# A change to a kernel

A Trainium2 kernel in Tile. Each change is traced through the code before it is run; then its result is given, and at the end why.

## The inputs

From the reference program:

~~~python
D_MODEL = 1024
BATCH = 1
SEQ = 256
DEPTH = 2
GRID_W = 64
CTX_LEN = 256
HEAD_DIM = 64
Q_BLOCK = 128
ROPE_THETA = 10000.0
EPS = 1e-6
N_EVEN = (DEPTH + 1) // 2
N_ODD = DEPTH // 2
A_WIDTH = D_MODEL // 2
A_GROUPS = A_WIDTH // HEAD_DIM
CHUNK = 128
B_HEADS = D_MODEL // (4 * HEAD_DIM)
B_WIDTH = B_HEADS * 2 * HEAD_DIM
E_SPLITS = (A_WIDTH, 2 * A_WIDTH, 2 * A_WIDTH + B_WIDTH, 2 * A_WIDTH + 2 * B_WIDTH)
E_IN = 2 * A_WIDTH + 3 * B_WIDTH
C_HEADS = (D_MODEL // 2) // HEAD_DIM
C_KV_HEADS = 2
C_GROUP = C_HEADS // C_KV_HEADS
C_WIDTH = C_HEADS * HEAD_DIM
C_KV_WIDTH = C_KV_HEADS * HEAD_DIM
D_WIDTH = D_MODEL // 2
D_BLOCKS = D_WIDTH // HEAD_DIM
CONV_W = 4
LRU_C = 8.0
O_SPLITS = (C_WIDTH, C_WIDTH + C_KV_WIDTH, C_WIDTH + 2 * C_KV_WIDTH, C_WIDTH + 2 * C_KV_WIDTH + D_WIDTH)
O_IN = C_WIDTH + 2 * C_KV_WIDTH + 2 * D_WIDTH
FFN_DIM = 2816
N_EXPERTS = 8
TOP_K = 2
kernel_name = 'hybrid_diffusion_gmlp_diffattn_gqa_rglru_moe'
~~~

The reference program's inputs, by name, type and shape:

~~~text
x: float32 [1, 256, 1024]
c: float32 [1, 1024]
ctx: float32 [1, 256, 1024]
c_ctx: float32 [1024]
w_mod: float32 [2, 1024, 6144]
b_mod: float32 [2, 6144]
norm_mix_g: float32 [2, 1024]
norm_ffn_g: float32 [2, 1024]
w_out: float32 [2, 1024, 1024]
e_w_in: float32 [1, 1024, 2560]
a_norm_g: float32 [1, 512]
a_ws: float32 [1, 8, 128, 128]
a_bs: float32 [1, 8, 128]
b_qnorm_g: float32 [1, 64]
b_knorm_g: float32 [1, 64]
b_lq1: float32 [1, 64]
b_lk1: float32 [1, 64]
b_lq2: float32 [1, 64]
b_lk2: float32 [1, 64]
b_subln_g: float32 [1, 128]
ffn_w1: float32 [1, 1024, 2816]
ffn_w3: float32 [1, 1024, 2816]
ffn_w2: float32 [1, 2816, 1024]
o_w_in: float32 [1, 1024, 1792]
c_qnorm_g: float32 [1, 64]
c_knorm_g: float32 [1, 64]
d_conv_w: float32 [1, 4, 512]
d_conv_b: float32 [1, 512]
d_wa: float32 [1, 2, 8, 64, 64]
d_ba: float32 [1, 2, 512]
d_wx: float32 [1, 2, 8, 64, 64]
d_bx: float32 [1, 2, 512]
d_lambda: float32 [1, 2, 512]
router_w: float32 [1, 1024, 8]
router_b: float32 [1, 8]
moe_w1: float32 [1, 8, 1024, 2816]
moe_w3: float32 [1, 8, 1024, 2816]
moe_w2: float32 [1, 8, 2816, 1024]
~~~

## The kernel

This version passes the check below. Parts that the changes do not touch are left out, as marked.

~~~python
import math
from collections import deque
from contextlib import ExitStack, nullcontext
import numpy as np
import concourse.bacc as bacc
import concourse.bass as bass
import concourse.tile as tile
from concourse import mybir
from concourse.bass_utils import run_bass_kernel_spmd
F32 = mybir.dt.float32
F32R = mybir.dt.float32r
I32 = mybir.dt.int32
# ... lines 13 to 17 left out
D = 1024
T = 256
FF = 2816
# ... lines 21 to 27 left out
CAPS = tuple(32 * g for g in GROUPS)
BUNDLES = (
    (((0, 0),) * 4,),
    (tuple((1, g) for g in range(4)), ((1, 4), (2, 0), (2, 1), (2, 2))),
    (((5, 0), (5, 1), (6, 0), (6, 1)),),
    (((3, 0), (3, 1), (3, 2), (4, 0)), ((4, 1), (4, 2), (7, 0), (7, 1))),
)
# ... lines 35 to 40 stand in the diff
    c[:, C_ID:C_ID + 128] = np.eye(128)
    c[:, C_TRI:C_TRI + 128] = np.triu(np.ones((128, 128)), 1)
    c[:, C_IOTA:C_IOTA + 128] = np.arange(128)
    c[:, C_IOTA2:C_IOTA2 + 128] = np.arange(128) % 32
    half = 16
    freqs = np.float32(10000.0) ** (-np.arange(half, dtype=np.float32) / np.float32(half))
    t = np.arange(T)
    cos = np.zeros((T, 64), np.float32)
    sin = np.zeros((T, 64), np.float32)
    for a, pos in enumerate((t // GRID_W, t % GRID_W)):
        ang = pos.astype(np.float32)[:, None] * freqs[None, :]
        for b, sgn in enumerate((1.0, -1.0)):
# ... lines 53 to 68 left out
def layout(inputs):
    a = {n: np.ascontiguousarray(np.asarray(v)) for n, v in inputs.items()}
    wr = a["router_w"][0].reshape(8, 128, NE).transpose(1, 0, 2).reshape(128, 64)
    vec = np.concatenate([a[n].reshape(-1, 128).T for n, _ in SMALL] + [wr], axis=1)
    brow = np.zeros((32, 512), np.float32)
    for q, (l, s) in enumerate(DEFERRED):
        for half in range(2):
            brow[q * 4 + half * 2:q * 4 + half * 2 + 2] = a["b_mod"][l, s * 1024 + half * 512:s * 1024 + half * 512 + 512]
    gone = [n for n, _ in SMALL if n != "norm_ffn_g"] + ["router_w"]
    return {**{n: v for n, v in a.items() if n not in gone}, "vec": np.ascontiguousarray(vec), "brow": brow, "cst": shape_constants()}
FILL = dict(
    k0=((0, 6),), v0=((0, 8),), va0=((0, 7),), ua0=((0, 9), (0, 4), (0, 5)), out0=(),
    ffn=((), ((0, 10),), ((0, 11),), ((1, 0), (1, 4)), ((1, 2), (1, 5)), ((1, 1), (1, 6)), ((1, 3), (1, 7)), ((1, 8), (1, 9)), ((1, 10), (1, 11))),
)
VEC = ((0, 9),)
DEFERRED = ((0, 2), (0, 5), (1, 2), (1, 3), (1, 4), (1, 5))
class Net:
    def __init__(self, tc, I, out):
        self.tc, self.nc, self.I, self.out = tc, tc.nc, I, out
        self.es = ExitStack()
# ... lines 89 to 94 stand in the diff
    def spawn(self, gen, delay=0):
        task = [delay, gen]
        self.tasks.append(task)
        if delay <= 0:
            self.advance(task)
    def advance(self, task):
        try:
# ... lines 102 to 104 left out
    def pump(self, n=1):
        for _ in range(n):
            for task in list(self.tasks):
                task[0] -= 1
                if task[0] <= 0:
                    self.advance(task)
    def drain(self):
        while self.tasks:
            self.pump()
    def pool(self, name, bufs=1, **k):
        return self.tc.tile_pool(name=name, bufs=bufs, reuse_waits="tile", **k)
    def ps(self, name="ps"):
        return self.pp.tile([128, 512], F32, tag="ps", name=name)
    def row(self, name="row", dt=F32):
        return self.rp.tile([128, 512], dt, tag="row", name=name)
    def split(self, hi, lo, src):
        a = self.nc.scalar.activation(hi, src, AF.Copy)
        return a.ins, self.nc.vector.tensor_tensor(lo, src, hi, op=ALU.subtract).ins
    def extra_weights(self, pool, raw, split, last=None):
        if pool is None:
            self.ring = deque(x for x in self.ring if x[0] is self.wp)
            self.xw = None
        else:
            self.ring.extendleft([(pool, "raw", raw)] * raw)
            self.xw = (pool, raw, split)
        self.xend = 1 << 30 if last is None else 1 + max(i for i, w in enumerate(self.plan) if w["key"] == last)
    def wtile(self, kind, dt):
        if kind == "raw":
            pool, tag, bufs = self.ring[0]
            self.ring.rotate(-1)
            return pool.tile([128, 2048], dt, tag=tag, name="raw", bufs=bufs)
        more = 0 if self.xw is None else self.xw[2]
# ... lines 137 to 151 stand in the diff
                for p0, p1, src in w["parts"]:
                    self.load = self.nc.sync.dma_start(w["raw"][p0:p1], src() if callable(src) else src)
            if w["split"] and splits > 0:
                splits -= 1
                if w["hl"] is None:
                    a, b = w["shape"]
                    hi, lo = (self.wtile(k, F32R)[:, 0:a * b].rearrange("p (a b) -> p a b", a=a) for k in ("whi", "wlo"))
                    nc, raw = self.nc, w["raw"]
                    nc.scalar.activation(hi, raw, AF.Copy)
                    n = 0 if self.share is None else int(self.share * b) // 32 * 32
                    nc.vector.tensor_tensor(lo[:, :, n:], raw[:, :, n:], hi[:, :, n:], op=ALU.subtract)
                    if n:
                        nc.gpsimd.tensor_tensor(lo[:, :, :n], raw[:, :, :n], hi[:, :, :n], op=ALU.subtract)
                    w["hl"] = (hi, lo)
    def W(self, key):
        w = self.plan[self.pos]
        assert w["key"] == key, (w["key"], key)
        self.ahead(None, 1 if w["split"] else 0)
        self.pos += 1
        self.last = w["raw"]
        return w["hl"] if w["split"] else w["raw"]
    def mm3(self, o, lh, ll, rh, rl, start, stop):
        mm = self.nc.tensor.matmul
        mm(o, lh, rh, start=start, stop=False)
        mm(o, lh, rl, start=False, stop=False)
        mm(o, ll, rh, start=False, stop=stop)
    def powm(self, out, ss, n):
        g = self.nc.gpsimd
        g.tensor_scalar(out, ss, 1.0 / n, EPS, op0=ALU.mult, op1=ALU.add)
        g.tensor_tensor(out, out, self.mhalf[:, 0:out.shape[-1]] if len(out.shape) == 2 else self.mhalf, op=ALU.pow)
    def setup(self):
        nc, I, es = self.nc, self.I, self.es
        self.cp = es.enter_context(self.pool("const"))
        self.xp = es.enter_context(self.pool("xres"))
        self.wp = es.enter_context(self.pool("weights"))
        self.ring.extend([(self.wp, "raw", 3)] * 3)
        self.mp = es.enter_context(self.pool("small", bufs=2))
        self.dp = es.enter_context(self.pool("dram", space=bass.MemoryType.DRAM))
        self.pp = es.enter_context(self.pool("psum", bufs=8, space=PSUM))
        cp = self.cp
        vec = cp.tile([128, I["vec"].shape[1]], F32, name="vec")
        nc.sync.dma_start(vec, I["vec"])
        self.ahead(2, 0)
# ... lines 195 to 198 left out
        X = self.xp.tile([128, 4, D], F32, name="X")
        self.X = X
        for b in range(4):
            nc.sync.dma_start(X[:, b], I["ctx" if b > 1 else "x"][0, (b % 2) * 128:(b % 2 + 1) * 128])
# ... lines 203 to 210 left out
        self.hs = ExitStack()
# ... lines 212 to 267 left out
        nc, I, cp, cst = self.nc, self.I, self.cp, self.cst
# ... lines 269 to 295 left out
    def plan_mod(self, *chunks):
        for l, ci in chunks:
            for h in range(2):
                src = self.I["w_mod"][l, h * 512:(h + 1) * 512, ci * 512:(ci + 1) * 512]
                self.plan_w(("mod", l, ci, h), src.rearrange("(k p) f -> p k f", p=128), (4, 512), False)
    def mod_chunk(self, l, ci, delay=1):
        nc, I = self.nc, self.I
        s, half = ci // 2, ci % 2
        ps = self.ps("pmod")
        for h in range(2):
            raw = self.W(("mod", l, ci, h))
            for k in range(4):
                nc.tensor.matmul(ps[k * 32:k * 32 + 32], self.cv[:, h * 4 + k], raw[:, k], start=h == 0, stop=h == 1,
                                 tile_position=(0, 32 * k))
        if (l, s) in DEFERRED:
            hi, lo = self.row("mrh", F32R), self.row("mrl", F32R)
# ... lines 312 to 339 left out
    def mod_vec(self, p, l, ci, delay):
        v = self.nc.vector
        s, half = ci // 2, ci % 2
        acc = [p.tile([128, 512], F32, tag="macc", name="macc", bufs=4) for _ in range(1 if l == 1 and s > 1 else 2)]
        for h in range(2):
            raw = self.W(("mod", l, ci, h))
# ... lines 346 to 353 left out
    def mod_sum(self, l, s, half, acc):
        nc = self.nc
        if (l, s) in DEFERRED:
            pr = self.ps("pmr")
            i = 32 - 2 * (DEFERRED.index((l, s)) * 2 + half)
            for j, a in enumerate(acc):
                hi, lo = self.row("mrh", F32R), self.row("mrl", F32R)
# ... lines 361 to 383 left out
    def mod_wide(self, pool, l, s, js=(0,), out=None, col=None):
# ... lines 385 to 389 left out
        for j in js:
            G = pool.tile([128, D], F32, tag="ga", name="ga", bufs=len(js)) if out is None else out
            src = d.rearrange("(a j) f -> j a f", j=2)[j]
            nc.sync.dma_start(G.rearrange("p (a f) -> p a f", a=2), src.partition_broadcast(128))
            Gs.append(G)
        if col is not None:
            src = d.rearrange("(a j) (k p) -> j p a k", j=2, p=128)[0]
# ... lines 397 to 399 left out
    def rms(self, b, scratch):
        nc = self.nc
        ss = self.mp.tile([128, 2], F32, tag="ss", name="ss", bufs=8)
        rs = self.mp.tile([128, 1], F32, tag="rs", name="rs", bufs=8)
# ... lines 404 to 408 left out
    def rstd(self, b, out):
        rs = self.rms(b, out)
        for i, o in enumerate(out):
            self.nc.vector.tensor_scalar(o, self.X[:, b, i * 512:(i + 1) * 512], rs, None, op0=ALU.mult)
    def norm_T(self, l, which, b, xn, k4):
# ... lines 414 to 422 left out
        for i in range(4):
            cs = slice(i * 128, (i + 1) * 128)
# ... lines 425 to 431 left out
        hi, lo = (h[:, ks, b * 128:(b + 1) * 128] for h in self.hT)
        nc.vector.tensor_copy(hi, t3)
        nc.vector.tensor_tensor(lo, t3, hi, op=ALU.subtract)
    def norm_block(self, l, which, b, ready=None):
# ... lines 436 to 442 left out
    def until(self, cond):
        while not cond():
            self.pump()
# ... lines 446 to 449 left out
    def rows_half(self, key, h, ps, blocks, n, w=None):
        nk = 2048 // n
        hi, lo = self.W((key, h)) if w is None else w
# ... lines 453 to 462 left out
        ps = [self.ps() for _ in blocks]
# ... lines 464 to 480 left out
    def head_norm_rope(self, ps, nh, tabs, b, perm=False):
        nc = self.nc
        W = nh * 64
        t1, qn = self.row("t1")[:, 0:W], self.row("qn")[:, 0:W]
        ss = self.mp.tile([128, 8], F32, tag="hss", name="hss", bufs=4)[:, 0:nh]
        rs = self.mp.tile([128, 8], F32, tag="hrs", name="hrs", bufs=4)[:, 0:nh]
        v3 = lambda a: a.rearrange("p (h d) -> p h d", d=64)
        nc.scalar.activation(t1, ps, AF.Square)
        nc.vector.tensor_reduce(ss, v3(t1), axis=AX.X, op=ALU.add)
# ... lines 490 to 513 left out
        nc.scalar.activation(out, ps, AF.Copy, scale=0.5)
# ... lines 515 to 520 left out
        self.nc.vector.tensor_tensor(lo, ps, hi, op=ALU.subtract)
# ... lines 522 to 528 left out
        order = [h * 4 + k for h in halves for k in range(4)]
# ... lines 530 to 535 left out
        def mm(kk, b, ps, w):
            bs = slice(b * 128, (b + 1) * 128)
            self.mm3(ps, yT[0][:, kk, bs], yT[1][:, kk, bs], w[0][:, kk % 4], w[1][:, kk % 4], kk == order[0], kk == order[-1])
        y_tile(order[0])
        y_tile(order[1])
        ps = [self.ps() for _ in blocks]
        for i, kk in enumerate(order):
# ... lines 543 to 575 left out
        Ps, ss = [], []
# ... lines 577 to 593 left out
        PT = self.row("PT")
# ... lines 595 to 608 left out
        nc.vector.tensor_tensor(v3(yb), v3(po), r4.unsqueeze(2).broadcast_to([128, 4, 128]), op=ALU.mult)
        nc.gpsimd.tensor_tensor(v3(yb), v3(yb), self.sub.unsqueeze(1).broadcast_to([128, 4, 128]), op=ALU.mult)
    def startup(self, mp):
        nc = self.nc
        X4 = range(4)
        with self.pool("start") as p:
# ... lines 615 to 653 left out
            self.drain()
# ... lines 655 to 658 left out
            self.drain()
# ... lines 660 to 665 left out
    def layer0_mixer(self):
        nc, I = self.nc, self.I
# ... lines 668 to 671 left out
        ps = self.startup(p)
        with self.pool("mix0b") as p:
# ... lines 674 to 705 left out
                    po = self.ps("po")
# ... lines 707 to 715 left out
                ss = self.mp.tile([128, 1], F32, tag="ss", name="ss", bufs=8)
                rs = self.mp.tile([128, 1], F32, tag="rs", name="rs", bufs=8)
# ... lines 718 to 749 left out
            self.drain()
# ... lines 751 to 765 left out
    def plan_ffn(self):
        I = self.I
        last = FF // 256 - 1
# ... lines 769 to 790 left out
                po = {(f, m): self.ps("ph") for f in range(2) for m in range(2)} if c == 0 else {}
# ... lines 792 to 800 left out
                                po[f, m] = self.ps("ph")
# ... lines 802 to 814 left out
            def down(cs, gs):
                ws = [self.W(("ffn_w2", c)) for c in cs]
                steps = [(g, w, f) for g, w in zip(gs, ws) for f in range(2)]
                for b2 in range(2):
                    py = {(b, n): self.ps("py") for b in (0, 1) for n in (0, 1)}
                    for i, ((gh, gl), w, f) in enumerate(steps):
                        for b in range(2):
                            bs = slice((b2 * 2 + b) * 128, (b2 * 2 + b + 1) * 128)
                            for n in range(2):
                                ns = slice(n * 512, (n + 1) * 512)
                                self.mm3(py[b, n], gh[:, f, bs], gl[:, f, bs], w[0][:, f, ns], w[1][:, f, ns], i == 0, i == len(steps) - 1)
                            self.pump()
                        if b2 == 0 and i == 0:
                            self.ahead()
                    for (b, n), o in py.items():
                        ns = slice(n * 512, (n + 1) * 512)
                        y, x = Y[:, b2 * 2 + b, ns], self.X[:, b2 * 2 + b, ns]
                        if cs[0] == 0:
                            nc.vector.tensor_copy(y, o)
                        elif cs[-1] < last:
                            nc.vector.tensor_tensor(y, y, o, op=ALU.add)
                        else:
                            t = self.row("res")
                            nc.vector.tensor_tensor(t, o, G[b2][:, ns], op=ALU.mult)
                            nc.vector.tensor_tensor(x, x, t, op=ALU.add)
                            if n == 1:
                                self.spawn(self.norm_block(1, 0, b2 * 2 + b, self.ready))
# ... lines 842 to 857 left out
        for m, dst in enumerate((rs, ivs)):
# ... lines 859 to 876 left out
    def lru(self, R, rs, ivs, As, gate, yr):
        nc = self.nc
        for group in LRU_GROUPS:
# ... lines 880 to 883 left out
            for t in group:
                for d, (r, iv, a) in enumerate(zip(rs, ivs, As)):
# ... lines 886 to 888 left out
                    xa, xb, init = a[:, t, 0:256], iv[:, t, 0:256], hc[:, 255:256]
                    if d:
                        va, vb = va[:, ::-1], vb[:, ::-1]
                        xa, xb = xa[:, ::-1], xb[:, ::-1]
# ... lines 893 to 901 left out
    def attend1(self, b, g, po, S, qT, kT, v, yr):
# ... lines 903 to 913 left out
        for n in range(2):
# ... lines 915 to 917 left out
            PT = self.row("PT")
# ... lines 919 to 934 left out
        for nm, c0 in (("q", 0), ("kv", 512), ("xr", 1280), ("g", 768)):
# ... lines 936 to 941 left out
    def layer1_mixer(self, p, yr):
        nc, I = self.nc, self.I
# ... lines 944 to 948 left out
        ready = self.ready
        with ExitStack() as es:
# ... lines 951 to 960 left out
            R = lp.tile([128, 4, 2, 512], F32, name="R")
            rs = [R[:, :, d] for d in range(2)]
# ... lines 963 to 985 left out
            def kv_proj():
                hi, lo = self.W(("kv", 0))
# ... lines 988 to 1000 left out
            def attention():
                while not all((n, b) in ready for n in "qk" for b in range(2 if n == "q" else 4)):
                    yield 1
                for b in range(2):
                    po = self.ps("po")
# ... lines 1006 to 1016 left out
            def xr_proj():
                for c in range(2):
                    hi, lo = self.W(("xr", c))
                    for f in range(2):
                        t = c * 2 + f
                        cs = slice(f * 128, (f + 1) * 128)
# ... lines 1023 to 1036 left out
            def gate_proj():
                for c in range(2):
                    hi, lo = self.W(("g", c))
                    for f in range(2):
                        cs = slice(f * 128, (f + 1) * 128)
# ... lines 1042 to 1056 left out
            self.drain()
    def moe_consts(self, p):
        nc, v = self.nc, self.nc.vector
        AB = p.tile([128, 2, 8], F32, name="AB")
        self.BA = p.tile([128, 2, D], F32, tag="xt", name="BA", bufs=1)
        for i in range(2):
            self.mod_wide(None, 1, 3 + i, out=self.BA[:, i], col=AB[:, i])
        for half in range(2):
            gr = self.row("gr")
            cs = slice(half * 512, (half + 1) * 512)
# ... lines 1067 to 1079 left out
        self.ss = p.tile([128, 2, 2], F32, name="ssr")
# ... lines 1081 to 1096 left out
    def moe_norm(self, b, c):
        nc, v = self.nc, self.nc.vector
        cs = slice(c * 512, (c + 1) * 512)
# ... lines 1100 to 1102 left out
        if c:
            rs = self.mp.tile([128, 1], F32, tag="rs", name="rs", bufs=8)
            nc.gpsimd.tensor_tensor(rs, self.ss[:, b, 0:1], self.ss[:, b, 1:2], op=ALU.add)
            self.powm(rs, rs, D)
# ... lines 1107 to 1110 left out
        xT = self.row("xT")
        nc.scalar.activation(xT, pt, AF.Copy)
        (v if c else nc.gpsimd).tensor_tensor(hr[:, cs], x[:, cs], A2[:, cs], op=ALU.mult)
# ... lines 1114 to 1116 left out
        elif b == 0:
# ... lines 1118 to 1123 left out
        if c:
            v.scalar_tensor_tensor(self.lg[:, b], pl, rs, self.lb, op0=ALU.mult, op1=ALU.add)
            rank = self.rt.tile([128, 1, 8], F32, name=f"rank{b}")
            self.ranks(self.rt, rank, self.lg[:, b:b + 1], 8)
            last = v.tensor_scalar(self.V[:, 4 + b], rank[:, 0], 1.5, None, op0=ALU.is_lt)
            with self.tc.issue_after(last.ins):
                for h in range(2):
                    hs = slice(h * 512, (h + 1) * 512)
                    v.scalar_tensor_tensor(hr[:, hs], hr[:, hs], rs, B2[:, hs], op0=ALU.mult, op1=ALU.add)
    def route(self, p, t, first):
# ... lines 1134 to 1146 left out
        self.slot = p.tile([128, 2, 8], F32, name="slot")
        S = p.tile([128, 8, 8], F32, name="S")
        def slots(r, src):
            v.scalar_tensor_tensor(self.slot[:, :, r], src[:, 2:4, r], 1.0, src[:, 4:6, r], op0=ALU.add, op1=ALU.mult)
            v.tensor_scalar(self.slot[:, :, r], self.slot[:, :, r], -1.0, None, op0=ALU.add)
        slots(slice(0, 1), V)
        first()
        self.pump(2)
        rk = t.tile([128, 1, 7], F32, name="rk")
        self.ranks(t, rk, V[:, 1:2, 1:8], 7)
        R = t.tile([128, 7, 7], F32, name="R")
        v.tensor_tensor(R, rk.broadcast_to([128, 7, 7]), cst[:, C_E:C_E + 7].unsqueeze(2).broadcast_to([128, 7, 7]), op=ALU.is_equal)
        def order(n, dst, src):
            VR = self.row("VR")[:, 0:n * 49].rearrange("p (n a b) -> p n a b", n=n, a=7)
            v.tensor_tensor(VR, src[:, :, 1:8].unsqueeze(2).broadcast_to([128, n, 7, 7]), R.unsqueeze(1).broadcast_to([128, n, 7, 7]), op=ALU.mult)
            v.tensor_copy(dst[:, :, 0:1], src[:, :, 0:1])
            v.tensor_reduce(dst[:, :, 1:8], VR, axis=AX.X, op=ALU.add)
        order(6, S[:, 0:6], V)
        over = t.tile([128, 8], F32, name="over")
        v.tensor_tensor(over, S[:, 1], cst[:, C_CAP:C_CAP + 8], op=ALU.is_gt)
        ints = p.tile([128, 17], I32, name="ints")
        v.tensor_copy(ints[:, 0:8], S[:, 0])
        self.eidx = [0] + [nc.values_load(ints[0:1, r:r + 1], engines=(SP,), min_val=0, max_val=NE - 1) for r in range(1, 8)]
        v.tensor_copy(ints[:, 8:16], over)
        v.tensor_reduce(over[:, 0:1], over, axis=AX.X, op=ALU.max)
        v.tensor_copy(ints[:, 16:17], over[:, 0:1])
        self.ints = ints
        slots(slice(1, 8), S)
        mx = t.tile([128, 2], F32, name="mx")
        b8 = lambda a: a.unsqueeze(2).broadcast_to([128, 2, 8])
        v.tensor_reduce(mx, lg, axis=AX.X, op=ALU.max)
# ... lines 1178 to 1180 left out
        v.tensor_reduce(mx, lg, axis=AX.X, op=ALU.add)
        v.reciprocal(mx, mx)
        v.tensor_tensor(gate, lg, b8(mx), op=ALU.mult)
        order(2, S[:, 6:8], gate)
        self.gate_s = S[:, 6:8]
    def dispatch(self, p, quad, X, out):
        nc, v = self.nc, self.nc.vector
        alone = quad[0] == quad[1]
        P = p.tile([128, 2, 128], F32R, tag="P1h", name="P1h", bufs=2)
        runs = []
        for s, (r, g) in enumerate(quad):
            if runs and runs[-1][0] == r:
                runs[-1][3] += 32
            else:
                runs.append([r, 32 * g, 32 * s, 32])
        with self.tc.issue_after(self.after) if self.after is not None else nullcontext():
# ... lines 1197 to 1202 left out
        for m in range(2):
            pg = self.ps("pg")
            for i, (src, b) in enumerate(((self.hh, 0), (self.hl, 0), (self.hh, 1), (self.hl, 1))):
                nc.tensor.matmul(pg, P[:, b], src[:, b, m * 512:(m + 1) * 512], start=i == 0, stop=i == 3)
            g = self.row("g")
            if m:
                v.tensor_copy(g, pg)
            else:
                nc.scalar.activation(g, pg, AF.Copy)
            rows.append(g)
        yield 1
        for m in range(2):
# ... lines 1215 to 1233 stand in the diff
        else:
            for s, (r, _) in enumerate(quad):
                ss = slice(s * 32, s * 32 + 32)
                after = v.tensor_copy(gs[ss], pt[ss, 256 + r:257 + r])
        if self.after is None:
            self.after = after.ins
        out.append((X, PT, gs))
    def moe_src(self, nm, r, rows, cols):
        def src():
            w = self.I[nm][0, 0:1] if r == 0 else self.I[nm][0, bass.ds(self.eidx[r], 1)]
# ... lines 1244 to 1251 stand in the diff
            yield "up", t, 0
# ... lines 1253 to 1339 stand in the diff
                    else:
                        nc.scalar.activation(dst, src, AF.Copy)
# ... lines 1342 to 1417 stand in the diff
            for b in range(2):
                nc.scalar.activation(self.hh[:, b], self.X[:, 2 + b], AF.Copy)
                for h in range(2):
                    hs = slice(h * 512, (h + 1) * 512)
                    last = (nc.vector if b else nc.gpsimd).tensor_tensor(self.hl[:, b, hs], self.X[:, 2 + b, hs], self.hh[:, b, hs].bitcast(F32), op=ALU.subtract)
            zero = []
            def gate2():
# ... lines 1425 to 1439 stand in the diff
                for r in range(NE):
                    over = nc.values_load(self.ints[0:1, 8 + r:9 + r], min_val=0, max_val=1)
# ... lines 1442 to 1449 stand in the diff
        for m in range(2):
            for b in range(2):
                cs = slice(m * 512, (m + 1) * 512)
                self.nc.sync.dma_start(self.out[0, b * 128:(b + 1) * 128, cs], self.X[:, b, cs])
    def build(self):
        nc, I = self.nc, self.I
        w = I["e_w_in"][0]
        self.plan_mod((0, 0))
        self.plan_rows("q0", w[:, 1024:1536], 512)
        q1 = self.plan.pop()
        self.plan_mod((0, 2), (0, 1), (0, 3))
        self.plan.append(q1)
        for nm, c0 in (("k0", 1536), ("v0", 2048), ("va0", 512), ("ua0", 0)):
            self.plan_rows(nm, w[:, c0:c0 + 512], 512)
            self.plan_mod(*FILL[nm])
        self.plan_out(0, (1, 0))
        self.plan_mod(*FILL["out0"])
# ... lines 1467 to 1473 stand in the diff
            ya, yb = self.layer0_mixer()
            self.layer0_out(ya, yb)
        self.ffn0()
        with self.pool("yr", bufs=4) as yp:
            yr = [yp.tile([128, 512], F32, tag="row", name="yr") for _ in range(4)]
            self.share = None
            with self.pool("mix1") as p:
                self.layer1_mixer(p, yr)
            with self.pool("moea") as p, self.pool("ga1") as gp, self.pool("moew") as wx:
                self.pa = p
                self.rows.close()
                self.rp = self.rows.enter_context(self.pool("rows1", bufs=7, side="right"))
                with self.pool("yT1", side="right") as yp1:
                    yT = [yp1.tile([128, 8, 256], F32R, name="y1" + s) for s in "hl"]
# ... lines 1488 to 1491 left out
                    def y_tile(t):
# ... lines 1493 to 1497 left out
                        else:
                            self.split(yT[0][:, t], yT[1][:, t], yr[t // 2][:, (t % 2) * 256:(t % 2 + 1) * 256])
                    self.out_proj(1, y_tile, yT, range(2), (1, 0), G, lambda b, c: self.spawn(self.moe_norm(b, c)))
                    self.drain()
# ... lines 1502 to 1507 left out
def kernel(**inputs):
    arrs = layout(inputs)
    nc = bacc.Bacc("TRN2", target_bir_lowering=False, num_devices=1)
    I = {n: nc.dram_tensor(f"in_{n}_dram", a.shape, mybir.dt.from_np(a.dtype), kind="ExternalInput").ap() for n, a in arrs.items()}
    out = nc.dram_tensor("out_0_dram", (1, T, D), F32, kind="ExternalOutput").ap()
    with tile.TileContext(nc) as tc:
        model(tc, I, out)
    r = run_bass_kernel_spmd(nc, [{f"in_{n}_dram": a for n, a in arrs.items()}], core_ids=[0])
    return np.asarray(r.results[0]["out_0_dram"])
~~~

## The check

Each version is built for the chip and then run in the instruction-level simulator with its race detector on. The run must end, and the outputs must be finite and agree with the reference within bounds. A version can fail by a data race, a semaphore race, a deadlock, NaN or inf, wrong values, a read of memory that it has not written, or a refusal by the build. The simulator fills memory that was never written with NaN and refuses most reads of bytes that still belong to an earlier tile. Tile gives a tile its slot at its first write; tiles of one tag take their slots in the order in which the code first writes them, while other ready work may be reordered; a deadlock over slots is found when the kernel is built.

## Change 1, to the kernel above

~~~diff
--- before.py
+++ after.py
@@ -35,6 +35,7 @@
 LEFT = (7, 3, 5, 3, 1, 2, 1, 1)
 EXTRA = 6
 CHUNKS = ((0, 1024), (1024, 1024), (2048, 768))
+ORDER = (0, 0, 1, 2, 0, 1, 2, 1, 2, 3, 3, 3)
 LRU_GROUPS = ((0, 1), (2, 3))
 def shape_constants():
     c = np.zeros((128, C_N), np.float32)
@@ -89,6 +90,7 @@
         self.cnt = {}
         self.xw = None
         self.ring = deque()
+        self.eidx = None
         self.share = self.after = None
         self.tasks = []
         self.plan, self.pos = [], 0
@@ -137,15 +139,17 @@
         i = self.cnt[kind] = self.cnt.get(kind, -1) + 1
         own = i % (2 + more) < 2
         return (self.wp if own else self.xw[0]).tile([128, 2048], dt, tag=kind, name=kind, bufs=2 if own else more)
-    def plan_w(self, key, src, shape, split=True):
+    def plan_w(self, key, src, shape, split=True, late=False):
         parts = src if isinstance(src, list) else [(0, 128, src)]
-        self.plan.append(dict(key=key, parts=parts, shape=shape, split=split, raw=None, hl=None))
+        self.plan.append(dict(key=key, parts=parts, shape=shape, split=split, late=late, raw=None, hl=None))
     def ahead(self, raws=None, splits=None):
         more = self.xw or (None, 0, 0)
         raws = len(self.ring) if raws is None else raws
         splits = 1 + more[2] if splits is None else splits
         end = self.pos + raws if self.xw is None else min(self.pos + raws, self.xend)
         for w in self.plan[self.pos:end]:
+            if w["late"] and self.eidx is None:
+                break
             if w["raw"] is None:
                 a, b = w["shape"]
                 w["raw"] = self.wtile("raw", F32)[:, 0:a * b].rearrange("p (a b) -> p a b", a=a)
@@ -1215,19 +1219,20 @@
             pg = self.ps("pgt")
             for k in range(4):
                 nc.tensor.transpose(pg[:, k * 128:(k + 1) * 128], rows[m][:, k * 128:(k + 1) * 128], self.ident)
-            dst = X[:, m * 4:m * 4 + 4].rearrange("p k t -> p (k t)")
+            dst = X[:, m * 4:m * 4 + 4]
+            src = pg.rearrange("p (k t) -> p k t", k=4)[:, :, 0:dst.shape[2]]
             if m:
-                v.tensor_copy(dst, pg)
+                v.tensor_copy(dst, src)
             else:
-                nc.scalar.activation(dst, pg, AF.Copy)
+                nc.scalar.activation(dst, src, AF.Copy)
         yield 1
         pt = self.ps("ptd")
         for b in range(2):
             nc.tensor.transpose(pt[:, b * 128:(b + 1) * 128], P[:, b].bitcast(F32), self.ident)
         for b in range(2):
             nc.tensor.matmul(pt[:, 256:264], P[:, b].bitcast(F32), self.gate_s[:, b], start=b == 0, stop=b == 1)
-        PT = p.tile([128, 2, 128], F32, tag="PT1h", name="PT1h", bufs=4)
-        gs = p.tile([128, 1], F32, tag="gs", name="gs", bufs=4)
+        PT = p.tile([128, 2, 128], F32R, tag="PT1h", name="PT1h", bufs=6)
+        gs = p.tile([128, 1], F32, tag="gs", name="gs", bufs=6)
         v.tensor_copy(PT, pt[:, 0:256].rearrange("p (b t) -> p b t", b=2))
         if len(runs) == 1:
             after = v.tensor_copy(gs, pt[:, 256 + runs[0][0]:257 + runs[0][0]])
@@ -1244,8 +1249,10 @@
             return w[:, rows, cols].rearrange("o (k p) f -> p (o k) f", p=128)
         return src
     @staticmethod
-    def moe_phases(bundles):
-        n = len(bundles) * len(CHUNKS)
+    def moe_steps(order):
+        return [(b, order[:i].count(b)) for i, b in enumerate(order)]
+    @staticmethod
+    def moe_phases(n):
         yield "up", 0, 0
         yield "up", 0, 1
         for t in range(1, n):
@@ -1253,87 +1260,96 @@
             yield "down", t - 1, 0
             yield "up", t, 1
         yield "down", n - 1, 0
-    def plan_moe(self, tag, bundles):
-        for kind, t, m in self.moe_phases(bundles):
-            bundle = bundles[t // len(CHUNKS)]
-            c0, n = CHUNKS[t % len(CHUNKS)]
-            rs = sorted({r for quad in bundle for r, _ in quad})
+    @staticmethod
+    def experts_of(bundle):
+        return sorted({r for quad in bundle for r, _ in quad})
+    def plan_moe(self, tag, bundles, order):
+        steps = self.moe_steps(order)
+        for kind, t, m in self.moe_phases(len(steps)):
+            bundle = bundles[steps[t][0]]
+            c0, n = CHUNKS[steps[t][1]]
             for i in range(4 if kind == "up" else n // 256):
-                for r in rs:
+                for r in self.experts_of(bundle):
                     if kind == "up":
                         src = self.moe_src(("moe_w1", "moe_w3")[m], r, slice(i * 256, (i + 1) * 256), slice(c0, c0 + n))
-                        self.plan_w((tag, kind, t, m, i, r), src, (2, n), False)
+                        self.plan_w((tag, kind, t, m, i, r), src, (2, n), False, r > 0)
                     else:
                         src = self.moe_src("moe_w2", r, slice(c0 + i * 256, c0 + (i + 1) * 256), slice(0, D))
-                        self.plan_w((tag, kind, t, m, i, r), src, (2, D), False)
-    def experts(self, p, tag, bundles, started=None):
+                        self.plan_w((tag, kind, t, m, i, r), src, (2, D), False, r > 0)
+    def experts(self, p, tag, bundles, order, started=None):
         nc, v = self.nc, self.nc.vector
         mm = nc.tensor.matmul
-        nch = len(CHUNKS)
+        steps = self.moe_steps(order)
         ready = {0: started} if started is not None else {}
         acc, st = {}, {}
+        def is_alone(quad):
+            return quad[0] == quad[1]
         def start(b):
-            if b in ready or b >= len(bundles):
-                return
             ready[b] = []
             n = len(bundles[b])
             X = self.pa.tile([128, n, 8, 128], F32, tag="xt" if n > 1 else "xq", name="xt", bufs=1)
             for q, quad in enumerate(bundles[b]):
                 self.spawn(self.dispatch(p, quad, X[:, q], ready[b]))
-        def products(quad, outs, lhs, w, n, first, last):
-            if quad[0] == quad[1]:
-                for s in range(n // 256):
-                    ss = slice(s * 32, s * 32 + 32)
-                    mm(outs[0][ss, 0:256], lhs[:, ss], w[quad[0][0]][:, s * 256:(s + 1) * 256], start=first, stop=last, tile_position=(0, s * 32))
+        def parts(quad, n):
+            if is_alone(quad):
+                return [slice(0, 256)]
+            m = min(n // 2, 512)
+            return [slice(c, c + m) for c in range(0, n, m)]
+        def places(quad, n):
+            return n // 8 if is_alone(quad) else 128
+        def product(bundle, quad, out, lhs, w, cs, first, last):
+            n = cs.stop - cs.start
+            if len(self.experts_of(bundle)) == 1:
+                mm(out[:, 0:n], lhs, w[quad[0][0]][:, cs], start=first, stop=last)
                 return
-            for h in range(len(outs)):
-                cs = slice(h * 512, min(n, h * 512 + 512))
-                if quad[0][0] == quad[3][0]:
-                    mm(outs[h][:, 0:cs.stop - cs.start], lhs, w[quad[0][0]][:, cs], start=first, stop=last)
-                    continue
-                for s, (r, _) in enumerate(quad):
-                    ss = slice(s * 32, s * 32 + 32)
-                    mm(outs[h][ss, 0:cs.stop - cs.start], lhs[:, ss], w[r][:, cs], start=first, stop=last, tile_position=(0, s * 32))
-        def parts(quad, n):
-            return [256] if quad[0] == quad[1] else [min(512, n - c) for c in range(0, n, 512)]
-        def places(quad, n):
-            return n // 8 if quad[0] == quad[1] else 128
-        def experts_of(bundle):
-            return sorted({r for quad in bundle for r, _ in quad})
+            for s, (r, _) in enumerate(quad):
+                ss = slice(s * 32, s * 32 + 32)
+                mm(out[ss, 0:n], lhs[:, ss], w[r][:, cs], start=first, stop=last, tile_position=(0, s * 32))
+        def product_alone(out, lhs, w, n, first, last):
+            for s in range(n // 256):
+                mm(out[s * 32:s * 32 + 32, 0:256], lhs, w[:, s * 256:(s + 1) * 256], start=first, stop=last, tile_position=(0, s * 32))
         def up(t, m):
-            b, (c0, n) = t // nch, CHUNKS[t % nch]
+            b, c = steps[t]
+            n = CHUNKS[c][1]
             bundle = bundles[b]
             ph = [[self.ps("ph") for _ in parts(quad, n)] for quad in bundle]
             for i in range(4):
-                w = {r: self.W((tag, "up", t, m, i, r)) for r in experts_of(bundle)}
+                w = {r: self.W((tag, "up", t, m, i, r)) for r in self.experts_of(bundle)}
                 for k in range(2):
                     kk = i * 2 + k
+                    wk = {r: x[:, k] for r, x in w.items()}
                     for q, quad in enumerate(bundle):
-                        products(quad, ph[q], ready[b][q][0][:, kk], {r: x[:, k] for r, x in w.items()}, n, kk == 0, kk == 7)
+                        lhs = ready[b][q][0][:, kk]
+                        if is_alone(quad):
+                            product_alone(ph[q][0], lhs, wk[quad[0][0]], n, kk == 0, kk == 7)
+                        else:
+                            for h, cs in enumerate(parts(quad, n)):
+                                product(bundle, quad, ph[q][h], lhs, wk, cs, kk == 0, kk == 7)
                         self.pump()
                 self.ahead()
             if m == 0:
                 st[t] = [[p.tile([128, 512], F32, tag="silu", name="silu", bufs=4) for _ in x] for x in ph]
             for q, quad in enumerate(bundle):
-                for h, wd in enumerate(parts(quad, n)):
-                    ps = slice(0, places(quad, n))
+                for h, cs in enumerate(parts(quad, n)):
+                    ps, wd = slice(0, places(quad, n)), cs.stop - cs.start
                     s, o = st[t][q][h][ps, 0:wd], ph[q][h][ps, 0:wd]
                     if m == 0:
                         nc.scalar.activation(s, o, AF.Silu)
                     else:
                         v.tensor_tensor(s, s, o, op=ALU.mult)
         def turn(t):
-            b, (c0, n) = t // nch, CHUNKS[t % nch]
+            b, c = steps[t]
+            n = CHUNKS[c][1]
             hid = []
             for q, quad in enumerate(bundles[b]):
                 g = p.tile([128, 8, 128], F32, tag="gt", name="gt", bufs=2)
                 m = places(quad, n)
-                for h, wd in enumerate(parts(quad, n)):
+                for h, cs in enumerate(parts(quad, n)):
                     pt = self.ps("ptg")
-                    nf = wd // 128
+                    nf = (cs.stop - cs.start) // 128
                     for f in range(nf):
                         nc.tensor.transpose(pt[:, f * m:(f + 1) * m], st[t][q][h][0:m, f * 128:(f + 1) * 128], self.ident[0:m, 0:m])
-                    dst = g[:, h * 4:h * 4 + nf, 0:m]
+                    dst = g[:, h * nf:(h + 1) * nf, 0:m]
                     src = pt[:, 0:nf * m].rearrange("p (f t) -> p f t", f=nf)
                     if h:
                         v.tensor_copy(dst, src)
@@ -1342,76 +1358,125 @@
                     yield 1
                 hid.append(g)
             st[t] = hid
-        def down(t):
-            b, (c0, n) = t // nch, CHUNKS[t % nch]
+        def gated(b, q, y, cs, ps=slice(0, 128)):
+            gs = ready[b][q][2]
+            return v.scalar_tensor_tensor(y[0], y[1], gs[ps], self.G2[ps, cs], op0=ALU.mult, op1=ALU.mult)
+        def scatter(b, ys, h):
+            for b2 in range(2):
+                po = self.ps("po")
+                for q, y in enumerate(ys):
+                    PT = ready[b][q][1][:, b2]
+                    for i, x in enumerate(y):
+                        one = PT if x.dtype == F32R else PT.bitcast(F32)
+                        mm(po, one, x, start=q + i == 0, stop=q + 1 == len(ys) and i + 1 == len(y))
+                x = self.X[:, b2, h * 512:(h + 1) * 512]
+                v.tensor_tensor(x, x, po, op=ALU.add)
+                yield 1
+        def finish(b):
+            bundle = bundles[b]
+            for q, quad in enumerate(bundle):
+                if is_alone(quad):
+                    y, PT = acc[b][q], ready[b][q][1]
+                    for s in range(4):
+                        ss = slice(s * 32, s * 32 + 32)
+                        gated(b, q, (y[ss], y[ss]), slice(s * 256, s * 256 + 256), ss)
+                    yield 2
+                    for b2 in range(2):
+                        for s in range(4):
+                            ss, cs = slice(s * 32, s * 32 + 32), slice(s * 256, s * 256 + 256)
+                            po = self.ps("po")[:, 0:256]
+                            mm(po, PT[ss, b2].bitcast(F32), y[ss], start=True, stop=True, tile_position=(s * 32, 0))
+                            v.tensor_tensor(self.X[:, b2, cs], self.X[:, b2, cs], po, op=ALU.add)
+                        yield 1
+                    return
+            for h in range(2):
+                cs = slice(h * 512, h * 512 + 512)
+                ys = []
+                for q in range(len(bundle)):
+                    y = acc[b][q][:, cs]
+                    gated(b, q, (y, y), cs)
+                    hi, lo = self.row("yh", F32R), self.row("yl", F32R)
+                    self.split(hi, lo, y)
+                    ys.append((hi, lo))
+                yield 2
+                yield from scatter(b, ys, h)
+        def down(t, final):
+            b, c = steps[t]
+            n = CHUNKS[c][1]
             bundle = bundles[b]
             py = [[self.ps("py") for _ in parts(quad, D)] for quad in bundle]
-            for i in range(n // 256):
-                w = {r: self.W((tag, "down", t, 0, i, r)) for r in experts_of(bundle)}
-                for f in range(2):
-                    ff = i * 2 + f
-                    for q, quad in enumerate(bundle):
-                        g = st[t][q]
-                        if quad[0] == quad[1]:
-                            s = ff // 2
-                            lhs = g[:, ff % 2, s * 32:s * 32 + 32]
-                            for s in range(4):
-                                ss = slice(s * 32, s * 32 + 32)
-                                mm(py[q][0][ss, 0:256], lhs, w[quad[0][0]][:, f, s * 256:(s + 1) * 256], start=ff == 0, stop=ff == n // 128 - 1, tile_position=(0, s * 32))
-                        else:
-                            products(quad, py[q], g[:, ff], {r: x[:, f] for r, x in w.items()}, D, ff == 0, ff == n // 128 - 1)
-                        self.pump()
+            ni = n // 256
+            for i in range(ni):
+                w = {r: self.W((tag, "down", t, 0, i, r)) for r in self.experts_of(bundle)}
+                for hs in ((0,), (1,)) if i == ni - 1 else ((0, 1),):
+                    for f in range(2):
+                        ff = i * 2 + f
+                        a, z = ff == 0, ff == n // 128 - 1
+                        wf = {r: x[:, f] for r, x in w.items()}
+                        for q, quad in enumerate(bundle):
+                            g = st[t][q]
+                            if is_alone(quad):
+                                if 0 in hs:
+                                    s = ff // 2 * 32
+                                    product_alone(py[q][0], g[:, ff % 2, s:s + 32], wf[quad[0][0]], D, a, z)
+                            else:
+                                for h in hs:
+                                    product(bundle, quad, py[q][h], g[:, ff], wf, parts(quad, D)[h], a, z)
+                            self.pump()
                 self.ahead()
-            if c0 == 0:
-                acc[b] = [p.tile([128, 2, 512], F32, tag="yacc", name="yacc", bufs=3) for _ in bundle]
+            if final:
+                return py
+            if c == 0:
+                acc[b] = [p.tile([128, 256], F32, tag="yq", name="yacc", bufs=1) if is_alone(quad) else
+                          self.X[:, 2 + q] if b == 1 else p.tile([128, D], F32, tag="yacc", name="yacc", bufs=2)
+                          for q, quad in enumerate(bundle)]
             for q, quad in enumerate(bundle):
-                for h, wd in enumerate(parts(quad, D)):
-                    y, o = acc[b][q][:, h, 0:wd], py[q][h][:, 0:wd]
-                    if c0 == 0:
+                for h, cs in enumerate(parts(quad, D)):
+                    y, o = acc[b][q][:, cs], py[q][h][:, 0:cs.stop - cs.start]
+                    if c == 0:
                         nc.scalar.activation(y, o, AF.Copy)
                     else:
                         v.tensor_tensor(y, y, o, op=ALU.add)
-        def finish(b):
-            for q, quad in enumerate(bundles[b]):
-                _, PT, gs = ready[b][q]
-                y = acc[b][q]
-                if quad[0] == quad[1]:
-                    z = p.tile([128, 2, 512], F32, tag="yacc", name="yacc", bufs=3)
-                    nc.gpsimd.memset(z, 0.0)
-                    for s in range(4):
-                        ss, cs = slice(s * 32, s * 32 + 32), slice(s * 256, s * 256 + 256)
-                        v.scalar_tensor_tensor(z[ss, s // 2, s % 2 * 256:s % 2 * 256 + 256], y[ss, 0, 0:256], gs[ss], self.G2[ss, cs], op0=ALU.mult, op1=ALU.mult)
-                    y = z
-                else:
-                    for m in range(2):
-                        v.scalar_tensor_tensor(y[:, m], y[:, m], gs, self.G2[:, m * 512:(m + 1) * 512], op0=ALU.mult, op1=ALU.mult)
-                yield 2
-                for m in range(2):
-                    for b2 in range(2):
-                        po = self.ps("po")
-                        mm(po, PT[:, b2], y[:, m], start=True, stop=True)
-                        x = self.X[:, b2, m * 512:(m + 1) * 512]
-                        v.tensor_tensor(x, x, po, op=ALU.add)
-                        yield 1
-        start(0)
-        for kind, t, m in self.moe_phases(bundles):
-            b, c = divmod(t, nch)
+        def end(b, py):
+            for h in range(2):
+                cs = slice(h * 512, h * 512 + 512)
+                ys = []
+                for q in range(len(py)):
+                    y = p.tile([128, 512], F32, tag="silu", name="yend", bufs=4)
+                    gated(b, q, (y, py[q][h]), cs)
+                    ys.append((y,))
+                yield from scatter(b, ys, h)
+        def begin(i):
+            if i < len(steps) and steps[i][1] == 0 and steps[i][0] not in ready:
+                start(steps[i][0])
+        begin(0)
+        n = len(steps)
+        for kind, t, m in self.moe_phases(n):
+            b, c = steps[t]
             if kind == "up":
-                if c == 0 and m == 0:
-                    self.until(lambda: len(ready[b]) == len(bundles[b]))
-                if c == 1 and m == 0:
-                    start(b + 1)
+                if m == 0:
+                    if c == 0:
+                        self.until(lambda: len(ready[b]) == len(bundles[b]))
+                    begin(t + 1)
                 up(t, m)
                 if m == 1:
                     self.spawn(turn(t), 1)
             else:
                 self.until(lambda: not isinstance(st[t][0], list))
-                down(t)
-                if c == nch - 1:
+                if t == n - 1:
+                    self.spawn(finish(b))
+                py = down(t, t == n - 1)
+                if t == n - 1:
+                    self.drain()
+                    for _ in end(b, py):
+                        pass
+                elif c == len(CHUNKS) - 1 and t < n - 1:
                     self.spawn(finish(b))
         self.drain()
     def moe(self, gp):
         nc = self.nc
+        self.ring.extendleft([(self.wp, kind, 2) for kind in ("whi", "wlo") for _ in range(2)])
+        self.ahead()
         with self.pool("moeb") as p:
             self.hh = p.tile([128, 2, D], F32R, name="hh")
             self.hl = p.tile([128, 2, D], F32R, name="hl")
@@ -1425,15 +1490,13 @@
                 yield 16
                 self.G2, = self.mod_wide(gp, 1, 5)
             def first():
-                X = self.pa.tile([128, 8, 128], F32, tag="xq", name="xt", bufs=1)
+                X = self.pa.tile([128, 8, 32], F32, name="xt")
                 self.spawn(self.dispatch(p, BUNDLES[0][0], X, zero))
             with self.pool("route") as t:
                 self.route(self.pa, t, first)
             self.spawn(gate2())
-            self.ring.extendleft([(self.wp, kind, 2) for kind in ("whi", "wlo") for _ in range(2)])
-            with self.tc.issue_after(last.ins):
-                self.ahead()
-            self.experts(p, 0, BUNDLES, zero)
+            self.ahead()
+            self.experts(p, 0, BUNDLES, ORDER, zero)
             self.store()
             any_over = nc.values_load(self.ints[0:1, 16:17], min_val=0, max_val=1)
             with self.tc.If(any_over > 0):
@@ -1442,8 +1505,8 @@
                     with self.tc.If(over > 0):
                         bundles = (tuple(tuple((r, g + j) for j in range(4)) for g in range(GROUPS[r], GROUPS[r] + LEFT[r], 4)),)
                         self.after = None
-                        self.plan_moe(1 + r, bundles)
-                        self.experts(p, 1 + r, bundles)
+                        self.plan_moe(1 + r, bundles, (0,) * 3)
+                        self.experts(p, 1 + r, bundles, (0,) * 3)
                 self.store()
             self.extra_weights(None, 0, 0)
     def store(self):
@@ -1467,7 +1530,7 @@
         self.plan_ffn()
         self.plan_in1()
         self.plan_out(1, (1, 0))
-        self.plan_moe(0, BUNDLES)
+        self.plan_moe(0, BUNDLES, ORDER)
         self.setup()
         self.ready0, self.ready = set(), set()
         with ExitStack() as self.es2:
~~~

### Trace

1. Hunks in order.
- `ORDER`: 12 steps over the four bundles.
- `self.eidx = None`; `plan_w` gains `late`; `ahead` breaks at a late entry while `eidx` is None.
- `dispatch`: `dst`/`src` become 3-D, cut to `dst.shape[2]`; `PT` becomes F32R; `PT1h` and `gs` get bufs 6.
- `moe_steps`, `moe_phases(n)`, `plan_moe` follow `order`.
- `experts`: new `parts`, `product`, `product_alone`, `gated`, `scatter`, `finish`, `end`, `begin`; tags `yq` (1), `yacc` (2, [128, D]), `silu`, `row`, `ps` (8); `acc[1]` lives in `self.X[:, 2 + q]`.
- `moe`: ring extension and `ahead()` move to the top; the first `X` is [128, 8, 32]; `issue_after(last.ins)` is dropped.
- Overflow and `build` calls pass an order.

2. Steps. `moe_steps(ORDER)` gives t0 (0,0), t1 (0,1), t2 (1,0), t3 (2,0), t4 (0,2), t5 (1,1), t6 (2,1), t7 (1,2), t8 (2,2), t9 (3,0), t10 (3,1), t11 (3,2). Each bundle meets chunks 0, 1, 2 once. Phases run up0.0, up0.1, then for each t: up t.0, down t-1, up t.1, and at the end down 11. `plan_moe` and `experts` walk the same phases and the same `experts_of`, so the key assert in `W` holds.

3. Early `ahead()`. Is `self.eidx[r]` read before `route` sets it? `late` is `r > 0`, and the break comes before any tile is taken. Entries for r = 0 use `self.I[nm][0, 0:1]`, which needs no index. The second `ahead()` follows `route`. Closed by `if w["late"] and self.eidx is None: break`.

4. Alone bundle shapes. `X` is [128, 8, 32], so `dst.shape[2]` = 32 and `src` takes 32 of each 128 columns. `lhs = ready[0][0][0][:, kk]` is [128, 32]; `product_alone` writes partitions s·32..s·32+32 at column tile s·32, n // 256 times (4, 4, 3). The four groups share a bank but lie in different quadrants, which the Trainium skill's PSUM page calls independent. `places` = 128, 128, 96 matches the written partitions.

5. `parts` for other quads. n = 1024 gives m = 512, two parts; n = 768 gives m = 384, slices 0:384 and 384:768. In `turn`, nf = 3, and `dst = g[:, h*3:(h+1)*3]` fills indices 0..5 in column order. `down` reads ff = 0..5 for ni = 3. For the last i, `hs` (0,) runs f = 0, 1 and then (1,) repeats them, so each `py[q][h]` has one start at ff = 0 and one stop. `product` takes the full-width matmul only when the bundle has one expert; otherwise four column tiles, valid for quad (1,0..3) too.

6. Tag `xt`/`xq`, bufs 1. `begin(t + 1)` starts bundle 1 at t1 (n = 2, tag `xt`), bundle 2 at t2 (n = 1, tag `xq`), bundle 3 at t8 (tag `xt`). Bundle 0's tile now has no explicit tag and a different shape, so it no longer holds `xq` while bundle 2 needs it through t8. Whether its default tag, from `name="xt"`, joins tag `xt` would matter: bundle 0's `X` is read up to up(4,1), while bundle 1's `xt` tile is written at t1 and read by up(2,0), before up(4) on the in-order TensorE queue. The default tag follows the tile's name ("Default tag = variable name", here `name="xt"`, as in `name=f"rank{b}"`). So this tile falls under tag `xt` in `self.pa`, beside `BA` (`tag="xt", name="BA", bufs=1`).

7. Following step 6. Writes under `xt` come in code order: `BA`, bundle 0's `X`, bundle 1's `X`. With one slot, bundle 1's first write waits for up(4,1) matmuls; those follow up(2,0) in program order, which reads bundle 1's `X`. The scheduler may reorder ready work, so t4 could be pulled ahead, but its weights, `ph` and `silu` tiles are first written after those of t2 and t3 within their tags. The `ps` tag has 8 slots; t2 and t3 take far more than 8 tiles before t4's `ph`, and they cannot be released without bundle 1's `X`. That closes a cycle. It rests on how a missing `tag` with a given `name` resolves; if the tag were the variable `X`, no cycle forms. The default `bufs` of pool `moea` against the explicit `bufs=1` is not shown to differ.

8. `acc[1]` in `X[:, 2 + q]`. `X[:, 2:4]` is read into `hh`/`hl` before; `store` uses only b = 0, 1. Tile orders the overwrite at down(2) after those reads. Readers of `X[:, 2:]` in left-out lines cannot be checked.

9. `yacc`, bufs 2. Bundle 2 takes one at down(3), freed in finish(2) after down(8); bundle 3 takes two at down(9). The second waits for finish(2), whose gating and split are issued during up(9,1). No cycle.

10. `PT1h`/`gs`, bufs 6: quads number 1+2+1+2 = 6, so nothing waits in the main path. In `scatter`, `hi`/`lo` are F32R and meet the F32R `PT`; `end` passes F32 `y` with `PT.bitcast(F32)`.

11. Final step. At t = 11, `self.spawn(finish(b))` precedes `down(11, True)`. `acc[3]` holds chunks 0 and 1, written by down(9) and down(10). finish gates and scatters those; `end` gates `py` (chunk 2) and scatters it. Gating is linear, so the sum is complete and counted once; the `elif` excludes a second finish.

12. PSUM at t = 11. Four `py` tiles stay live through `end`; `scatter` takes one `po` at a time, each released by its VectorE add. Five of eight. `py` tiles are first written at i = 0, during finish's `yield 2`. In up(t,0) for two quads, four `ph` are freed by Silu before `py`; `silu` (bufs 4) is freed by `turn`, and `yend` reuses it after turn(11). `row` has 4 slots: finish takes four per h, and h = 1 reuses the slots freed by h = 0's scatter, issued earlier.

13. Alone finish. Four row-tiled matmuls each get their own `self.ps("po")`, so different row tiles never share a bank, as the PSUM page requires. Each `gated` has `y[ss]`, `gs[ss]` and `G2[ss, cs]` starting at one partition. `G2` comes from `gate2`, 16 pumps after spawn, long before down(4).

14. Overflow path. r = 0 has LEFT 7, two quads of one expert, order (0,0,0): `start` at `begin(0)`, tag `xt`, `acc` from `yacc` because b = 0. Consistent.

15. Weighing. Index, shape, accumulation and PSUM checks close. The one open fault is steps 6 and 7: the tile named `xt` without a tag shares the one-slot tag `xt` with bundle 1's tile while both must live from t1 to t4, if the name supplies the tag. The passing form set `tag="xq"` with the same name, an override that the change removes. That cycle would be present on every schedule and be found at build. Forecast: a slot deadlock, with a pass as the main alternative.

Verdict before the run: it deadlocks (chance of passing: 35 in 100).

### Result

The version deadlocked.

~~~text
DeadlockException: Deadlock detected!
Tile xt_6693 (needed by I-6749, InstActivation from kernel.py::1227) is waiting for a slot of tag 'xt' (without tag= or offset=, a tile's tag is its name) of pool 'moea' (bufs=1); all of that tag's slots are held by xt_6459.
Tile P1h_8954 (needed by I-8955, InstTensorScalarPtr from kernel.py::1204) is waiting for a slot of tag 'P1h' (without tag= or offset=, a tile's tag is its name) of pool 'moeb' (bufs=2); all of that tag's slots are held by P1h_6909, P1h_8949.
Tile raw_6918 (needed by I-6919, InstDMACopy from kernel.py::157) is waiting for a slot of tag 'raw' (without tag= or offset=, a tile's tag is its name) of pool 'weights' (bufs=3); all of that tag's slots are held by raw_6690, raw_6895, raw_6905.
If the tiles on a line above must be live at the same time, raise bufs= for their tag or give some of them another tag.
  line 1576, in kernel: with tile.TileContext(nc) as tc:
~~~

## Trying a fix

Steps 6 and 7 found it. `xt_6693`, needed at line 1227, is bundle 1's `X`; `xt_6459` is bundle 0's untagged `X`, holding the only `xt` slot of `moea` until up(4,1). The `P1h` and `raw` lines are queues behind it. Bundle 0's tile needs its own tag; `xq` would block bundle 2.

~~~diff
--- before.py
+++ after.py
@@ -1491,5 +1491,5 @@
                 self.G2, = self.mod_wide(gp, 1, 5)
             def first():
-                X = self.pa.tile([128, 8, 32], F32, name="xt")
+                X = self.pa.tile([128, 8, 32], F32, tag="x0", name="x0", bufs=1)
                 self.spawn(self.dispatch(p, BUNDLES[0][0], X, zero))
             with self.pool("route") as t:
~~~

With tag `x0`, bundle 1's `X` waits only for `BA`, whose slot comes free before the experts start, and bundle 2 keeps `xq`. Bundle 0's tile can then live to up(4,1). The cost is 8 * 32 * 4 = 1024 bytes per partition in `moea`; against that, `yacc` and `yq` together shrink by 3 KiB while `PT1h` grows by 2 KiB. A space refusal, or a second fault behind the deadlock, remains possible. Chance of passing: 83 in 100.

The patched version was refused by the build.

~~~text
ValueError: Not enough space for pool "route" with 0.8125 kb per partition, max_allocated=0 in MemoryType.SB. There was 0.78125 kb per partition left
  Pool allocated at kernel.py:1495
  line 1577, in kernel: model(tc, I, out)
  line 1570, in model: Net(tc, I, out).build()
  line 1568, in build: self.es.close()
~~~

### A second try, on top of the first

The run ends in a space refusal, before any verdict on slots: the first cause is not refuted, but its patch fell short on space. Pool `route`, opened at line 1495 inside `moea` and `moeb`, needs 0.8125 KiB per partition and 0.78125 is left: 32 bytes short. Tag `x0` took 1024. A repair has to free 32 bytes in a pool open beside `route`. `PT1h` has 6 buffers of 2 * 128 * 4 = 1024 bytes, one for every quad, but six are not needed at once. Bundle 0's `PT` is last read by finish(0), spawned after down(4); bundle 3 starts at `begin` before up(8,0). By then at most bundles 1, 2 and 3 hold 2 + 1 + 2 = 5. One buffer fewer frees 1 KiB and keeps `x0`.

~~~diff
--- before.py
+++ after.py
@@ -1232,5 +1232,5 @@
         for b in range(2):
             nc.tensor.matmul(pt[:, 256:264], P[:, b].bitcast(F32), self.gate_s[:, b], start=b == 0, stop=b == 1)
-        PT = p.tile([128, 2, 128], F32R, tag="PT1h", name="PT1h", bufs=6)
+        PT = p.tile([128, 2, 128], F32R, tag="PT1h", name="PT1h", bufs=5)
         gs = p.tile([128, 1], F32, tag="gs", name="gs", bufs=6)
         v.tensor_copy(PT, pt[:, 0:256].rearrange("p (b t) -> p b t", b=2))
~~~

The 1024 bytes freed in `moeb` exceed the 32 missing, so `route` should fit. The sixth `PT` now waits for finish(0), whose four row-tiled matmuls per `b2` are issued by the pumps of up(5,1), well before up(8,0), and need nothing from bundle 3, so no cycle arises. An overflow pass has at most two quads. The main risk is a fault further on, which neither run has reached: another slot cycle, a race or wrong values. Chance of passing: 84 in 100.

The patched version passed the check.

The run confirms that `x0` with five `PT1h` buffers fits and ends the cycle, in the simulator and not on a chip. That `BA` gives up its slot before the experts start rests on left-out lines; the first message bears it out, since `xt_6459` already held that slot. The patch cures the fault. It gives up one added buffer: the sixth `PT` waits for finish(0). "A repair has to free 32 bytes in a pool open beside `route`" is too narrow, since a smaller `route` would also do. `gs` also needs only five of its six.

## Why change 1 failed

The deciding rule, which the message states, is that a tile without `tag=` or `offset=` takes its name as its tag. Before the change the same name stood with `tag="xq"`, and bundles ran one after another. The conflict is real in the code, since one slot cannot hold two tiles that are live together.

The first patch met a second rule: every tag without `offset=` reserves the size of its largest tile times its `bufs` in its pool, and the pools open together share the space of a partition. The shared tag had hidden the cost of a separate slot.

On a chip. The build stops while the instructions are being ordered, so no program exists and nothing reaches a chip.

The trace in hindsight. Steps 6 and 7 decided it. They rested on an inference about the default tag, which the message settles, along with `bufs=1` for `moea`.

Step 10 counts six quads rightly, but that is a total and not the number live at once, which is five. The trace made no total of space, and the first try met that limit.

Step 9 is wrong in a detail: `spawn` advances a task without delay at once, so the gating and split of h = 0 in finish(2) are issued right after down(8), and only those of h = 1 later. Its conclusion of no cycle stands.

Step 8 left readers of `X[:, 2:]` in left-out lines unchecked, and step 4 assumed the left-out selection code for an alone quad. The patched version keeps those lines, so the simulator found no fault there.

To carry over. When a change drops or alters `tag=` on a tile, or reorders loop steps so that lifetimes overlap, resolve the tag, from `name=` where neither `tag=` nor `offset=` is given, and count the tiles of that tag live at once against `bufs`. Before giving a tile its own slot, total the space of the pools open with it.
